# A change to a kernel

A Trainium2 kernel in raw Bass. Each change is traced through the code before it is run; then its result is given, and at the end why.

## The inputs

From the reference program:

~~~python
D_MODEL = 1024
BATCH = 1
SEQ = 512
DEPTH = 1
HEAD_DIM = 64
ATTN_SCALE = HEAD_DIM ** -0.5
SWA_Q_HEADS = 8
SWA_KV_HEADS = 2
SWA_GROUP = SWA_Q_HEADS // SWA_KV_HEADS
SWA_WINDOW = 128
SWA_BLOCK = 128
MOBA_HEADS = 8
MOBA_BLOCK = 256
MOBA_TOPK = 3
MOBA_Q_CHUNK = 32
NUM_BUCKETS = 32
MAX_EXACT = NUM_BUCKETS // 2
MAX_DISTANCE = 2048
N_ATTN_HEADS = SWA_Q_HEADS + MOBA_HEADS
SWA_Q_W = SWA_Q_HEADS * HEAD_DIM
SWA_KV_W = SWA_KV_HEADS * HEAD_DIM
MOBA_W = MOBA_HEADS * HEAD_DIM
N_BRANCHES = 2
IN_WIDTHS = (SWA_Q_W, SWA_KV_W, SWA_KV_W, MOBA_W, MOBA_W, MOBA_W, D_MODEL, D_MODEL)
IN_TOTAL = SWA_Q_W + 2 * SWA_KV_W + 3 * MOBA_W + N_BRANCHES * D_MODEL
D_FF = 4 * D_MODEL
N_MOD = 6
RMS_EPS = 1e-6
DEPTH_2 = 2
N_EVEN = (DEPTH_2 + 1) // 2
N_ODD = DEPTH_2 // 2
MIX_W = D_MODEL
A_WIDTH = MIX_W // 2
A_GROUPS = 8
A_GDIM = A_WIDTH // A_GROUPS
CHUNK = 128
B_WIDTH = MIX_W // 2
B_HEADS = 8
B_HDIM = B_WIDTH // B_HEADS
QBLOCK = 128
C_HEADS = 4
C_V = MIX_W // C_HEADS
def setup_inputs(seed=0):
    out = dict(first_inputs(seed))
    for name, value in second_inputs(seed + 1).items():
        if name != "x":
            out[name + "_2"] = value
    return out
def setup_inputs(seed=0):
    import zlib
    import numpy as np
    out = dict(_drawn_inputs(seed))
    spreads = {}
    factors = {'norm1_g': 7.591,
     'norm2_g': 2.879,
     'attn_sinks': 64.0,
     'sg_ln_g_2': 4.029,
     'sg_ln_b_2': 8.0,
     'sb_q_norm_g_2': 6.675,
     'sb_k_norm_g_2': 6.704,
     'od_conv_b_2': 8.0,
     'od_i_b_2': 64.0,
     'od_out_norm_g_2': 3.662}
    for name, (base, spread) in spreads.items():
        noise = np.random.default_rng([zlib.crc32(name.encode()), seed]).standard_normal(out[name].shape)
        drawn = base * np.exp(spread * noise) if base else spread * noise
        out[name] = jnp.asarray(drawn.astype(out[name].dtype))
    for name, factor in factors.items():
        out[name] = (out[name] * factor).astype(out[name].dtype)
    return out
~~~

## The kernel

This version passes the check below. Parts that the changes do not touch are left out, as marked.

~~~python
from contextlib import ExitStack
import numpy as np
import concourse.bass as bass
from concourse import mybir
P = 128
S = 512
KT = 8
F32 = mybir.dt.float32
F32R = mybir.dt.float32r
ALU = mybir.AluOpType
ACT = mybir.ActivationFunctionType
AX = mybir.AxisListType.X
NEG = -1.0e30
# ... lines 14 to 17 left out
COLS = {}
_at = 0
for _name, _n in (("ada_b", 48), ("norm1", 8), ("norm2", 8), ("final", 8), ("mix0", 8), ("mix1", 8),
                  ("mlp0", 8), ("mlp1", 8), ("sinks", 8), ("qn", 1), ("kn", 1), ("convw", 32), ("convb", 8),
                  ("ong", 8), ("ib", 1), ("fb", 1)):
    COLS[_name] = (_at, _at + _n)
    _at += _n
NPAR = _at
CC = {"ident": (0, 128), "ones": (128, 256), "bd": (256, 384), "U": (384, 512), "tri": (512, 640),
# ... lines 27 to 34 stand in the diff
        plan += [f, ("ada", 16 + 2 * n), ("ada", 17 + 2 * n)]
    plan += [("gb", n) for n in range(8)]
    plan += [("br", n) for n in range(8)] + [("wo", n) for n in range(8)]
    def mlp(tag):
# ... lines 39 to 53 left out
def build(nc, W, X, CV, PAR, CON, OH, LNG, LNB, SGB, SGW, RB, OUT):
    scr = nc.dram_tensor("bias_scratch", (16, 640), F32)
    plan = chunk_plan()
    engines = ("sync", "scalar", "vector", "gpsimd", "tensor")
    queue = {e: [] for e in engines}
    count, waited, sems = {}, {}, {}
    with ExitStack() as ctx:
        def sb(name, shape, dt=F32):
            return ctx.enter_context(nc.sbuf_tensor(name, shape, dt))
        def put(eng, fn, waits, sem, by=1):
            for t in waits:
                if t is not None and waited.get((eng, t[0]), 0) < t[1]:
                    waited[(eng, t[0])] = t[1]
                    queue[eng].append(("w", t))
            if sem is None:
                queue[eng].append(("i", fn, None, 0))
                return None
            if sem not in sems:
                sems[sem] = ctx.enter_context(nc.semaphore(sem))
            count[sem] = count.get(sem, 0) + by
            queue[eng].append(("i", fn, sem, by))
            return (sem, count[sem])
        def pe(fn, waits=(), sem=None):
            return put("tensor", fn, waits, sem)
        def act(fn, waits=(), sem="act"):
            return put("scalar", fn, waits, sem)
        def dve(fn, waits=(), sem="dve"):
            return put("vector", fn, waits, sem)
        def pool(fn, waits=(), sem="pool"):
            return put("gpsimd", fn, waits, sem)
        def dma(fn, sem, waits=(), eng="sync"):
            return put(eng, fn, waits, sem, 16)
# ... lines 86 to 89 left out
        XT = sb("XT", [P, KT, S])
        par = sb("par", [P, NPAR])
        con = sb("con", [P, NCON])
        mod = sb("mod", [P, 48])
        gs = sb("gs", [P, 24])
        TMP = sb("TMP", [P, 4, S])
        CSB = sb("CSB", [P, 1024])
        SQ = sb("SQ", [P, S])
# ... lines 98 to 100 left out
        bank_free = [()] * 8
        def ps(b, lo=0, hi=S):
            return PSB[b][:, lo:hi]
        def pc(name, j=0):
            return par[:, COLS[name][0] + j:COLS[name][0] + j + 1]
# ... lines 106 to 110 left out
            def take(self, *shape):
                n = 1
                for d in shape:
                    n *= d
                v = ARENA[:, self.at:self.at + n]
                self.at += n
                assert self.at <= ARENA_N, self.at
                if len(shape) == 2:
                    v = v.rearrange("p (a b) -> p a b", b=shape[1])
                if len(shape) == 3:
                    v = v.rearrange("p (a b c) -> p a b c", b=shape[1], c=shape[2])
                return v
        def r32(ap):
            return ap.bitcast(F32)
        nchunk = len(plan)
        split_ids = [i for i, (k, _) in enumerate(plan) if k != "ada"]
        split_no = {i: n for n, i in enumerate(split_ids)}
        raw_free = [None] * NRAW
        raw_tok = [None] * nchunk
# ... lines 130 to 136 stand in the diff
                state["dma"] += 1
                r = i % NRAW
                raw_tok[i] = dma(lambda e, i=i, r=r: e.dma_start(RAW[:, r, :], W[i]), f"raw{r}", [raw_free[r]])
        def release(i, tok):
# ... lines 141 to 157 left out
        def take(key):
            i = state["next"]
            assert plan[i] == key, (plan[i], key)
            state["next"] += 1
            while key[0] != "ada" and state["split"] <= split_no[i]:
# ... lines 163 to 169 stand in the diff
        WIDE, NARROW = (0, 1, 4, 5), (0, 1)
        ring = {"n": 0, "banks": WIDE}
        def gbank():
            b = ring["banks"][ring["n"] % len(ring["banks"])]
# ... lines 174 to 179 stand in the diff
                run.append((i, split_no[i] % NHL, gbank(), rhs, evac))
            end = []
            for k in range(KT):
                if k == 5 and mid is not None:
                    mid()
                for i, s, b, rhs, _ in run:
                    hi, lo, tok = rhs(k)
                    wh, wl = WH[:, s, 128 * k:128 * k + 128], WL[:, s, 128 * k:128 * k + 128]
                    pe(lambda e, b=b, wh=wh, hi=hi, k=k: e.matmul(ps(b), wh, hi, start=(k == 0), stop=False),
                       [hl_tok[i], tok, *(bank_free[b] if k == 0 else ())])
                    pe(lambda e, b=b, wh=wh, lo=lo: e.matmul(ps(b), wh, lo, start=False, stop=False))
                    t = pe(lambda e, b=b, wl=wl, hi=hi, k=k: e.matmul(ps(b), wl, hi, start=False, stop=(k == KT - 1)),
                           (), "mm" if k == KT - 1 else None)
                    if k == KT - 1:
                        hl_free[s] = t
                        end.append(t)
            if end_ is not None:
                split_ahead()
                end_()
            for (_, _, b, _, evac), t in zip(run, end):
                bank_free[b] = evac(b, t)
            split_ahead()
        def vgemm(tag, c0, rhs, banks, evac):
            def part(c):
# ... lines 204 to 209 stand in the diff
                for tt in range(4):
                    b = banks[tt]
                    for kk in range(2):
                        k = 2 * c + kk
                        hi, lo, tok = rhs(k)
                        h1, l1 = hi[:, 128 * tt:128 * tt + 128], lo[:, 128 * tt:128 * tt + 128]
                        wh, wl = WH[:, s, 512 * kk:512 * kk + 512], WL[:, s, 512 * kk:512 * kk + 512]
                        pe(lambda e, b=b, k=k, h1=h1, wh=wh: e.matmul(ps(b), h1, wh, start=(k == 0), stop=False),
                           [hl_tok[i], tok, *(bank_free[b] if k == 0 else ())])
                        pe(lambda e, b=b, h1=h1, wl=wl: e.matmul(ps(b), h1, wl, start=False, stop=False))
                        last = k == KT - 1
                        t = pe(lambda e, b=b, l1=l1, wh=wh, last=last: e.matmul(ps(b), l1, wh, start=False, stop=last),
                               (), "mm" if (tt == 3 and kk == 1) or last else None)
                    done.append(t)
                hl_free[s] = t
                if c == 3:
                    for tt in range(4):
                        bank_free[banks[tt]] = evac(tt, banks[tt], done[tt])
                split_ahead()
            return [lambda c=c: part(c) for c in range(4)]
        def ada(j):
            i = take(("ada", j))
            r = i % NRAW
            c0 = COLS["ada_b"][0] + j
# ... lines 234 to 238 left out
        tmp_free = [()] * 4
# ... lines 240 to 245 left out
        ident = cc("ident")
        sq_state = {"t": None, "free": None}
        def square_in(k, tok):
# ... lines 249 to 253 left out
            tq = act(lambda e: e.activation(TMP[:, j, :], XT[:, k, :], ACT.Square), [tok, *tmp_free[j]], "sq")
            sq_state["t"] = dve(lambda e: e.tensor_tensor(SQ[:], SQ[:], TMP[:, j, :], ALU.add), [tq, sq_state["t"]], "ssq")
            tmp_free[j] = (sq_state["t"],)
        def token_sums(tiles, b, c0):
            for tt in range(4):
                for n, (ap, tok) in enumerate(tiles):
                    t = pe(lambda e, tt=tt, ap=ap, n=n: e.matmul(PSB[b][:, c0 + tt:c0 + tt + 1],
                                                                 ap[:, 128 * tt:128 * tt + 128], ones1,
                                                                 start=(n == 0), stop=(n == len(tiles) - 1)),
                           [tok, t_con, *bank_free[b]], "ss" if tt == 3 and n == len(tiles) - 1 else None)
            return t
# ... lines 265 to 286 left out
        def fold(k, tok, g, dst, waits):
            hi, lo = dst[0][:, k, :], dst[1][:, k, :]
            t2 = act(lambda e: e.activation(hi, XT[:, k, :], ACT.Identity, scale=g(k)), [tok, *waits], "n_hi")
# ... lines 290 to 292 left out
        def folded(out, g, dst, waits, then):
            def f(k, tok):
                out[k] = fold(k, tok, g, dst, waits())
                then(k, tok)
            return f
        def norm_x(trs, g, shift, dst, gtok, after):
            out = []
            for k in range(KT):
                j = tmp()
                t1 = dve(lambda e, j=j, k=k: e.scalar_tensor_tensor(TMP[:, j, :], XT[:, k, :], g(k), ps(7),
# ... lines 303 to 313 left out
        def split_psum(dst, k, after):
            def f(b, t):
                hi, lo = dst[0][:, k, :], dst[1][:, k, :]
                t2 = act(lambda e: e.activation(hi, ps(b), ACT.Copy), [t, after], "o_hi")
                t3 = dve(lambda e: e.tensor_tensor(lo, ps(b), r32(hi), ALU.subtract), [t2], "o_lo")
# ... lines 319 to 333 left out
        def mlp(tag, rhs, dst, gcol, xtok, t_read, then, scaled):
            for blk in range(4):
                hid = [None] * KT
                jobs = []
                for n in range(8):
                    def ev(b, t, n=n):
                        j = tmp()
                        hi, lo = dst[0][:, n, :], dst[1][:, n, :]
                        if scaled:
                            t1 = dve(lambda e: e.scalar_tensor_tensor(TMP[:, j, :], ps(b), 0.0, SQ[:], ALU.max, ALU.mult),
                                     [t, RS["t"], *tmp_free[j]], "rr")
                            t2 = act(lambda e: e.activation(TMP[:, j, :], TMP[:, j, :], ACT.Square), [t1], "sqr")
                        else:
                            t1 = act(lambda e: e.activation(TMP[:, j, :], ps(b), ACT.Relu), [t, *tmp_free[j]], "relu")
                            t2 = dve(lambda e: e.tensor_tensor(TMP[:, j, :], TMP[:, j, :], TMP[:, j, :], ALU.mult),
                                     [t1], "sqr")
                        t3 = act(lambda e: e.activation(hi, TMP[:, j, :], ACT.Copy), [t2, t_read], "h_hi")
# ... lines 351 to 357 left out
                for job in jobs[2 if blk == 0 else 0:]:
                    gemm(job)
                mlp_in["t"] = ("mm", count["mm"])
                for n in range(8):
                    gemm(((tag + "o", 8 * blk + n), lambda k: hid[k],
                          add_x(n, gcol, xtok, then if blk == 3 else None)))
                t_read = ("mm", count["mm"])
            return t_read
        t_csb = dma(lambda e: e.dma_start(CSB[:], bass.AP(CV.tensor, CV.offset, [[0, P], [1, 1024]])), "d_c",
# ... lines 367 to 373 stand in the diff
        ohm = ar.take(640)
        rbt = ar.take(16)
        vbias = ar.take(640)
        t_oh = dma(lambda e: e.dma_start(oh[0:32, :], OH[0:32]), "d_oh", eng="scalar")
        t_oh = dma(lambda e: e.dma_start(ohm[0:16, :], OH[32:48]), "d_oh", eng="scalar")
# ... lines 379 to 388 stand in the diff
            ada(8 + k)
# ... lines 390 to 396 stand in the diff
        bank_free[6] = (t,)
        t = act(lambda e: e.activation(nrs, nrs, ACT.Sqrt), [t], "sqrt")
        t = dve(lambda e: e.reciprocal(nrs, nrs), [t], "rs")
# ... lines 400 to 417 stand in the diff
        def h1(k):
            return h1t[k]
        for n, (lo, hi) in enumerate(((0, 512), (512, 640))):
            t = pe(lambda e, lo=lo, hi=hi, n=n: e.matmul(PSB[2 + n][0:16, 0:hi - lo], rbt[0:32, :], oh[0:32, lo:hi],
                                                         start=True, stop=True), [t_oh], "vb")
            t_v = dve(lambda e, lo=lo, hi=hi, n=n: e.tensor_tensor(vbias[0:16, lo:hi], PSB[2 + n][0:16, 0:hi - lo],
                                                                   ohm[0:16, lo:hi], ALU.add), [t, t_oh], "vb_sb")
            bank_free[2 + n] = (t_v,)
        t_scr = dma(lambda e: e.dma_start(scr.ap(), vbias[0:16, :]), "d_scr", [t_v], eng="gpsimd")
        ar = Arena()
        QA = ar.take(4, S)
# ... lines 429 to 434 left out
        ER = ar.take(3, 1280)
        PT = ar.take(2, 1280)
# ... lines 437 to 442 left out
        tq = {}
        def keep(name, n, dst):
            def f(b, t):
                r = act(lambda e: e.activation(dst, ps(b), ACT.Copy), [t, t_arena, t_xs_end], "ev")
# ... lines 447 to 454 stand in the diff
            tq["va"] = act(lambda e: e.activation(TMP[:, j_va, :], ps(b), ACT.Copy), [t, *tmp_free[j_va]], "ev")
            return (tq["va"],)
        gemm((("va", 0), h1, ev_va))
        t_vb = [None] * 4
        def ev_vb(tt, b, t):
            t_vb[tt] = act(lambda e: e.activation(VB[:, tt, :], ps(b), ACT.Copy), [t, t_arena], "ev")
            return (t_vb[tt],)
        for part in vgemm("vb", 0, h1, [2, 3, 4, 5], ev_vb):
# ... lines 463 to 466 left out
        tmp_free[j_va] = (t,)
        t_va = act(lambda e: e.activation(VA.rearrange("p a b -> p (a b)"), ps(6), ACT.Copy), [t, t_arena], "ev")
        bank_free[6] = (t_va,)
# ... lines 470 to 476 left out
        pt_free = [()] * 2
        sm_free = [()] * 3
        hs = {}
# ... lines 480 to 485 left out
        def softmax_block(q, z, i, psap, width, t_T, t_mm, off, init, t_init):
            E = ER[:, z, off:off + width]
# ... lines 488 to 490 left out
            t2 = act(lambda e: e.activation(E, E, ACT.Exp, bias=mn, scale=-1.0, accum_out=sm[:, z, 8 + i:9 + i]),
                     [t1], "exp")
            return t1, t2
        def swa_a(h, q, z):
            c, r0 = h % 4, 64 * (h // 4)
            t_T = load_bias(h, q, 256)
            for i in range(4):
# ... lines 498 to 505 left out
                if i % 2:
                    for ii in (i - 1, i):
                        w2 = 128 if ii == 0 else 256
                        t1, t2 = softmax_block(q, z, ii, ps(b, 256 * (ii % 2), 256 * (ii % 2) + w2), w2, t_T, t,
# ... lines 510 to 513 left out
        def swa_n(h, q, z):
# ... lines 515 to 520 left out
            for i in range(4):
                w = 128 if i == 0 else 256
                E = ER[:, z, 256 * i:256 * i + w]
# ... lines 524 to 527 left out
        def swa_b(h, q, z):
            t_p = []
            for half in range(2):
                b = 4 + half
                for i in (2 * half, 2 * half + 1):
                    for jj in range(1 if i == 0 else 2):
                        c0 = 256 * (i % 2) + 128 * jj
                        src = ER[:, z, 256 * i + 128 * jj:256 * i + 128 * jj + 128]
                        last = i % 2 == 1 and jj == 1
# ... lines 537 to 539 left out
                    act(lambda e, b=b: e.activation(PT[:, q, 0:128], ps(b, 0, 128), ACT.Copy), [t, *pt_free[q]], "ptA")
                    r = act(lambda e, b=b: e.activation(PT[:, q, 256:512], ps(b, 256, 512), ACT.Copy), (), "ptA")
                else:
                    r = dve(lambda e, b=b: e.tensor_copy(PT[:, q, 512:1024], ps(b)), [t, *pt_free[q]], "ptD")
# ... lines 544 to 565 left out
        MOFF = [0, 128, 384, 768]
        OFF = [0, 512, 896, 1152]
        WID = [512, 384, 256, 128]
        def mb_a(h, q, z):
# ... lines 570 to 573 left out
            for i, (b, c0) in enumerate([(2, 0), (2, 128), (3, 0), (7, 0)]):
# ... lines 575 to 580 left out
                for ii in ([] if i == 0 else [0, 1] if i == 1 else [i]):
                    w2 = 128 * (ii + 1)
                    c2 = [0, 128, 0, 0][ii]
                    t1, t2 = softmax_block(q, z, ii, ps(b, c2, c2 + w2), w2, t_T, t, MOFF[ii], 3.0e38, None)
                    bank_free[b] = (t1,)
            tr_free[q] = (t1,)
            hs[("m", h)] = t2
        def mb_n(h, q, z):
            t = dve(lambda e: e.reciprocal(sm[:, z, 20:24], sm[:, z, 8:12]), [hs[("m", h)]], "dn")
            for i in range(4):
                E = ER[:, z, MOFF[i]:MOFF[i] + 128 * (i + 1)]
                t3 = dve(lambda e, i=i, E=E: e.tensor_scalar(E, E, sm[:, z, 20 + i:21 + i], None, ALU.mult),
# ... lines 593 to 617 stand in the diff
            for jb in range(4):
                t = pe(lambda e, jb=jb: e.matmul(PSB[b][r0:r0 + 64, 128 * jb:512], VB[:, jb, 64 * h:64 * h + 64],
                                                 PT[:, q, OFF[jb]:OFF[jb] + WID[jb]],
                                                 start=(jb == 0), stop=(jb == 3)),
                       [*hs[("m", h)], *t_vb, *(bank_free[b] if jb == 0 else ())], "pv" if jb == 3 else None)
            pt_free[q] = (t,)
# ... lines 624 to 643 left out
        side = [f_gemm(("qb", n), h1, keep("qb", n, QB[:, n, :])) for n in range(4)]
        side += [f_gemm(("kb", n), h1, keep("kb", n, KB[:, n, :])) for n in range(4)]
        side += [f_gemm(("ga", n), h1, keep_ga(n)) for n in range(8)]
        for n, f in enumerate(side):
            fill += [f, f_ada(16 + 2 * n)]
        steps = [("s", h) for h in (0, 4, 1, 5, 2, 6, 3, 7)] + [("m", h) for h in range(8)]
        stage_a = {"s": swa_a, "m": mb_a}
        stage_n = {"s": swa_n, "m": mb_n}
# ... lines 652 to 657 stand in the diff
        for n in range(len(steps) + 2):
            if n >= 2:
                stage(stage_b, n - 2)
            if 1 <= n <= len(steps):
# ... lines 662 to 667 stand in the diff
                b, t = stage(stage_c, n - 2)
                if kind == "s" and h >= 4:
                    close(B, att, b, t, h - 4, None)
                if kind == "m" and h % 2 == 1:
# ... lines 672 to 677 stand in the diff
        ar = Arena()
        GB = ar.take(8, S)
        for n in range(8):
            gemm((("gb", n), h1, ev_gate(GB[:, n, :], t_gb, n, [t_qk_end])))
            t_ga[n] = act(lambda e, n=n: e.activation(XT[:, n, :], XT[:, n, :], ACT.Sigmoid), [t_ga[n]], "sg")
        t_h1_end = ("mm", count["mm"])
        mrg = [None] * KT
        xtok = [None] * KT
        for n in range(8):
# ... lines 687 to 706 left out
            t1 = dve(lambda e, n=n, j=j, b=bb[0]: e.tensor_tensor(TMP[:, j, :], ps(b), XT[:, n, :], ALU.mult),
# ... lines 708 to 710 left out
            t2 = dve(lambda e, n=n, j2=j2, b=bb[1]: e.tensor_tensor(TMP[:, j2, :], ps(b), GB[:, n, :], ALU.mult),
                     [t, t_gb[n], *tmp_free[j2]], "mrg")
            bank_free[bb[1]] = (t2,)
            t3 = dve(lambda e, j=j, j2=j2: e.tensor_tensor(TMP[:, j, :], TMP[:, j, :], TMP[:, j2, :], ALU.add),
# ... lines 715 to 773 left out
        ar = Arena()
# ... lines 775 to 777 left out
        MX = ar.take(4, S)
# ... lines 779 to 788 left out
        t_old = [("mrg", count["mrg"]), t_pv_end, t_qk_end]
        def bcast(ap, n):
            return bass.AP(ap.tensor, ap.offset, [ap.ap[0], [0, n], ap.ap[1]])
        tq = {}
# ... lines 793 to 891 left out
        bank_free[6] = (xtok[7],)
# ... lines 893 to 898 left out
        def spatial():
            for gp in range(4):
                b = gbank()
                for tt in range(4):
                    for g in (2 * gp, 2 * gp + 1):
                        r0 = 64 * (g % 2)
                        last = tt == 3 and g % 2 == 1
# ... lines 906 to 914 left out
        def ev_u(n):
            def f(b, t):
# ... lines 917 to 919 left out
                t2 = dve(lambda e: e.tensor_tensor(TMP[:, j, :], TMP[:, j, :], MX[:, n, :], ALU.mult),
                         [t1, t_mx[n]], "um")
                hi, lo = A[0][:, n, :], A[1][:, n, :]
                t3 = act(lambda e: e.activation(hi, TMP[:, j, :], ACT.Copy), [t2, t_mlp_end], "n_hi")
                t4 = dve(lambda e: e.tensor_tensor(lo, TMP[:, j, :], r32(hi), ALU.subtract), [t3], "n_lo")
                tmp_free[j] = (t4,)
                y[n] = (hi, lo, t4)
                return (t0,)
            return f
        spatial()
# ... lines 930 to 935 stand in the diff
        PIECES = [(0, 512), (512, 1024), (1024, 1280)]
        z_free = [(), (), (t_spg, *t_mx)]
        st_ring = {"n": 0}
# ... lines 939 to 946 left out
        def st_a(h, q, z):
            c, r0 = h // 2, 64 * (h % 2)
            Z, L = ZR[z], SP[:, q, :]
# ... lines 950 to 966 left out
        def st_b(h, q, z):
            Z, L = ZR[z], SP[:, q, :]
            U, ON = cc("U"), cc("ones")
# ... lines 970 to 973 left out
            for part, (lo, hi) in zip(parts, PIECES):
# ... lines 975 to 980 left out
                td = dve(lambda e, b=b, lo=lo, hi=hi: e.tensor_tensor(Z[:, lo:hi], Z[:, lo:hi], ps(b, 0, hi - lo),
                                                                      ALU.subtract), [t], "zd")
                if lo == 0:
                    ts = diag_select(Z, td, NEG)
# ... lines 985 to 998 left out
        for n in range(10):
# ... lines 1000 to 1004 left out
            if n >= 2:
                b, t = st_c(n - 2, n % 2, (n - 2) % 3)
                if n % 2 == 1:
# ... lines 1008 to 1020 stand in the diff
        def h5(k):
            return h5t[k]
        ar = Arena()
# ... lines 1024 to 1033 stand in the diff
        cs8 = ar.take(2, 32)
        at0 = ar.at
        CT = ar.take(2, 516)
        ar.at = at0
        WR = ar.take(2, 1280)
        t = pool(lambda e: e.memset(CT[:, 0, 0:3], 0.0), t_old, "pad")
        t_pad = pool(lambda e: e.memset(CT[:, 1, 0:3], 0.0), (), "pad")
        li, fx, t2r = LI[0:4, :], FX[0:4, :], T2[0:4, :]
        def ev_gates(b, t):
            t1 = dve(lambda e: e.tensor_tensor(li, PSB[b][0:4, :], SQ[0:4, :], ALU.mult), [t, RS["t"], *t_old], "rr")
# ... lines 1044 to 1047 left out
        def gates():
# ... lines 1049 to 1056 left out
            t = dve(lambda e: e.tensor_tensor(t2r, t2r, fx, ALU.add), [t], "gt")
            one = cc("ones")[0:4, :]
            ones512 = bass.AP(one.tensor, one.offset, [one.ap[0], [0, S]])
            t = dve(lambda e: e.tensor_tensor_scan(fx, ones512, t2r, 0.0, ALU.mult, ALU.subtract), [t, t_con], "gt")
            t = dve(lambda e: e.tensor_tensor(li, li, fx, ALU.subtract), [t], "gt")
            t = dve(lambda e: e.tensor_tensor_scan(t2r, li, li, 0.0, ALU.max, ALU.max), [t], "gt")
            t = dve(lambda e: e.scalar_tensor_tensor(fx, fx, -1.0, t2r, ALU.mult, ALU.subtract), [t], "gt")
# ... lines 1064 to 1069 stand in the diff
                j = tmp()
                tc = dve(lambda e: e.tensor_tensor(CT[:, q, 3:515], ps(b), SQ[:], ALU.mult),
# ... lines 1072 to 1090 stand in the diff
                r = act(lambda e, n=RS["n"]: e.activation(VO[:, tt, 512 * half:512 * half + 512], ps(b), ACT.Identity,
                                                          scale=n[:, tt:tt + 1]), [t, RS["tn"], *t_old], "ev")
                t_vo[half][tt] = r
# ... lines 1094 to 1100 stand in the diff
        def og(n):
            def f(b, t):
                o = OG[:, n % 4, :]
                t = dve(lambda e: e.tensor_tensor(o, ps(b), SQ[:], ALU.mult), [t, RS["t"], *og_free[n % 4], *t_old], "rr")
                t_og[n] = act(lambda e: e.activation(o, o, ACT.Sigmoid), [t], "sg")
                return (t,)
# ... lines 1107 to 1144 stand in the diff
            ts = hs[("w", h)]
            W = WR[:, q, :]
            sq_t = []
            for e_, b in ((0, 5), (1, 7)):
                for i in range(4):
                    l = VO[:, i, 256 * h + 128 * e_:256 * h + 128 * e_ + 128]
                    t = pe(lambda e, b=b, i=i, l=l: e.matmul(
                        ps(b, 128 * i, 512), l, W[:, OFF[i]:OFF[i] + WID[i]], start=(i == 0), stop=(i == 3)),
                        [ts, *t_vo[0], *(t_vo[1] if h >= 2 else ()), *(bank_free[b] if i == 0 else ())],
                        "nd" if i == 3 else None)
                j = tmp()
                tc = act(lambda e, e_=e_, b=b: e.activation(HT[:, e_, :], ps(b), ACT.Copy), [t, *ht_free["t"]], "num")
                tq_ = act(lambda e, j=j, b=b: e.activation(TMP[:, j, :], ps(b), ACT.Square), [*tmp_free[j]], "sq")
                bank_free[b] = (tq_,)
                sq_t.append((j, tq_, tc))
            for tt in range(4):
                for i in range(tt + 1):
                    w = W[:, OFF[i] + 128 * (tt - i):OFF[i] + 128 * (tt - i) + 128]
                    t = pe(lambda e, tt=tt, i=i, w=w: e.matmul(PSB[6][:, tt:tt + 1], w, ones1, start=(i == 0),
# ... lines 1164 to 1169 stand in the diff
            c = cs8[:, q, :]
            em = emc.rearrange("p (a b) -> p a b", b=4)[:, :, h]
            t = dve(lambda e: e.tensor_copy(c[:, 0:8], PSB[6][:, 0:8]), [t, *cs_free[q]], "hd")
            bank_free[6] = (t,)
            t = dve(lambda e: e.scalar_tensor_tensor(c[:, 8:12], c[:, 0:4], -1.0, c[:, 0:4], ALU.mult, ALU.max), [t], "hd")
            t = dve(lambda e: e.tensor_tensor(c[:, 8:12], c[:, 8:12], em, ALU.max), [t, t_em], "hd")
            t = dve(lambda e: e.reciprocal(c[:, 12:16], c[:, 8:12]), [t], "hd")
            t = dve(lambda e: e.tensor_tensor(c[:, 16:20], c[:, 4:8], c[:, 12:16], ALU.mult), [t], "hd")
            t = dve(lambda e: e.tensor_tensor(c[:, 16:20], c[:, 16:20], c[:, 12:16], ALU.mult), [t], "hd")
            t = dve(lambda e: e.tensor_scalar(c[:, 16:20], c[:, 16:20], 1.0 / 256, EPS, ALU.mult, ALU.add), [t], "hd")
            t = act(lambda e: e.activation(c[:, 16:20], c[:, 16:20], ACT.Sqrt), [t], "sqrt")
            t = dve(lambda e: e.reciprocal(c[:, 16:20], c[:, 16:20]), [t], "hd")
            t = dve(lambda e: e.tensor_tensor(c[:, 20:24], c[:, 16:20], c[:, 12:16], ALU.mult), [t], "hd")
            hs[("f", h)] = (t, sq_t[0][2], sq_t[1][2])
        ht_free = {"t": ()}
        def ml_c(h, q):
            t, *t_num = hs[("f", h)]
            tf = spread(cs8[:, q, 20:24], t, 4)
            cs_free[q] = (tf,)
            for e_ in range(2):
                k = 2 * h + e_
                j = tmp()
                t1 = dve(lambda e, k=k, e_=e_, j=j: e.scalar_tensor_tensor(
                    TMP[:, j, :], HT[:, e_, :], pc("ong", k), ps(4), ALU.mult, ALU.mult),
                    [tf, t_num[e_], *tmp_free[j]], "hn")
                t2 = dve(lambda e, k=k, j=j: e.tensor_tensor(TMP[:, j, :], TMP[:, j, :], OG[:, k % 4, :], ALU.mult),
                         [t1, t_og[k]], "hn")
                og_free[k % 4] = (t2,)
                hi, lo = A[0][:, k, :], A[1][:, k, :]
                t3 = act(lambda e, j=j, hi=hi: e.activation(hi, TMP[:, j, :], ACT.Copy), [t2, t_mlp_end], "n_hi")
                t4 = dve(lambda e, j=j, hi=hi, lo=lo: e.tensor_tensor(lo, TMP[:, j, :], r32(hi), ALU.subtract),
                         [t3], "n_lo")
                tmp_free[j] = (t4,)
                y[k] = (hi, lo, t4)
            bank_free[4] = (t1,)
            ht_free["t"] = (t1,)
# ... lines 1206 to 1213 stand in the diff
                t = pe(lambda e, i=i, b=b, c0=c0, src=src: e.transpose(
                    PSB[b][:, c0 + 4 * i:c0 + 4 * i + 4], src[0:4, 128 * i:128 * i + 128], con[0:4, 0:4]),
                    [hs["rows"], t_con, *bank_free[b]], "tr" if i == 3 and c0 else None)
# ... lines 1217 to 1252 stand in the diff
        put("sync", None, [("d_out", count["d_out"])], None)
        block = ctx.enter_context(nc.Block())
        def program(name):
            def body(eng):
                for item in queue[name]:
                    if item[0] == "w":
                        eng.wait_ge(sems[item[1][0]], item[1][1])
# ... lines 1260 to 1269 left out
def constants():
    con = np.zeros((P, NCON), np.float32)
# ... lines 1272 to 1291 left out
def kernel(**inputs):
# ... lines 1293 to 1299 left out
    win, ada = v["w_in"][0], v["ada_w"][0]
# ... lines 1301 to 1314 left out
    plan = chunk_plan()
    W = np.empty((len(plan), 128, 1024), np.float32)
# ... lines 1317 to 1345 left out
    con, oh = constants()
# ... lines 1347 to 1364 left out
~~~

## The check

Each version is built for the chip and then run in the instruction-level simulator with its race detector on. The run must end, and the outputs must be finite and agree with the reference within bounds. A version can fail by a data race, a semaphore race, a deadlock, NaN or inf, wrong values, a read of memory that it has not written, or a refusal by the build. The simulator fills memory that was never written with NaN and refuses most reads of bytes that still belong to an earlier tile.

## Change 1, to the kernel above

~~~diff
--- before.py
+++ after.py
@@ -27,8 +27,8 @@
       "cmask": (640, 768), "sel": (768, 1280)}
 NCON = 1280
 def chunk_plan():
-    plan = [("qa", 0), ("qa", 1), ("qa", 2)] + [("ada", j + d) for j in range(8) for d in (8, 0)]
-    plan += [("qa", 3), ("ka", 0), ("va", 0)]
+    plan = [("qa", 0), ("qa", 1)] + [("ada", j + d) for j in range(8) for d in (8, 0)]
+    plan += [("qa", 2), ("qa", 3), ("ka", 0), ("va", 0)]
     plan += [("vb", c) for c in range(4)]
     for n, f in enumerate([("qb", n) for n in range(4)] + [("kb", n) for n in range(4)]
                           + [("ga", n) for n in range(8)]):
@@ -130,7 +130,7 @@
         released = [False] * nchunk
         hl_free = [None] * NHL
         hl_tok = [None] * nchunk
-        state = {"dma": 0, "split": 0, "next": 0}
+        state = {"dma": 0, "split": 0, "next": 0, "late": False}
         def load_ahead():
             while state["dma"] < nchunk and (state["dma"] < NRAW or released[state["dma"] - NRAW]):
                 i = state["dma"]
@@ -163,7 +163,9 @@
                 assert split_ids[state["split"]] < state["dma"]
                 split_next()
             return i
-        def split_ahead():
+        def split_ahead(late=False):
+            if state["late"] != late:
+                return
             done = sum(1 for i in split_ids if i < state["next"])
             while state["split"] < min(done + NHL, len(split_ids)) and split_ids[state["split"]] < state["dma"]:
                 split_next()
@@ -174,6 +176,7 @@
             ring["n"] += 1
             return b
         def gemm(*jobs, mid=None, end_=None):
+            split_ahead(True)
             run = []
             for key, rhs, evac in jobs:
                 i = key if isinstance(key, int) else take(key)
@@ -204,6 +207,7 @@
                 nonlocal banks
                 if banks is None:
                     banks = [gbank() for _ in range(4)]
+                split_ahead(True)
                 i = take((tag, c0 + c))
                 s = split_no[i] % NHL
                 done = []
@@ -367,7 +371,8 @@
                     eng="scalar")
         load_ahead()
         t_par = dma(lambda e: e.dma_start(par[:], PAR), "d_par", eng="scalar")
-        t_x = dma(lambda e: e.dma_start(XT[:].rearrange("p k s -> p (k s)"), X), "d_x", eng="scalar")
+        t_x0 = [dma(lambda e, k=k: e.dma_start(XT[:, k:k + 2, :].rearrange("p k s -> p (k s)"), X[:, S * k:S * k + 2 * S]),
+                    f"d_in{k}", eng="scalar") for k in range(0, KT, 2)]
         t_con = dma(lambda e: e.dma_start(con[:], CON), "d_con", eng="scalar")
         ar = Arena()
         oh = ar.take(640)
@@ -379,10 +384,9 @@
         t_oh = dma(lambda e: e.dma_start(rbt[0:32, :], RB), "d_oh", eng="scalar")
         t_cs = act(lambda e: e.activation(CSB[:], CSB[:], ACT.Silu), [t_csb], "cs")
         A, B = RA
-        qa_at = [take(("qa", n)) for n in range(3)]
+        qa_at = [take(("qa", n)) for n in range(2)]
         xs, xn = (ARENA[:, o:o + 4096].rearrange("p (a b) -> p a b", b=S) for o in (2560, 9216))
-        sq = [act(lambda e, k=k: e.activation(xs[:, k, :], XT[:, k, :], ACT.Square), [t_x], "sq") for k in range(KT)]
-        t = t_xs_end = token_sums([(xs[:, k, :], sq[k]) for k in range(KT)], 6, 0)
+        sq = [act(lambda e, k=k: e.activation(xs[:, k, :], XT[:, k, :], ACT.Square), [t_x0[k // 2]], "sq") for k in range(KT)]
         n1 = COLS["norm1"][0]
         t_m, h1t = [None] * KT, [None] * KT
         def scale_shift(k):
@@ -390,7 +394,12 @@
             t = ada(k)
             t_m[k] = dve(lambda e: e.scalar_tensor_tensor(gs[:, 8 + k:9 + k], mod[:, 8 + k:9 + k], 1.0,
                                                           par[:, n1 + k:n1 + k + 1], ALU.add, ALU.mult), [t], "g1")
-        scale_shift(0)
+        t = sq[0]
+        for k in range(1, KT):
+            t = dve(lambda e, k=k: e.tensor_tensor(xs[:, 0, :], xs[:, 0, :], xs[:, k, :], ALU.add), [t, sq[k]], "ssq")
+            if k == 3:
+                scale_shift(0)
+        t = t_xs_end = token_sums([(xs[:, 0, :], t)], 6, 0)
         scale_shift(1)
         nrs = NS[:, 7, 0:4]
         t = dve(lambda e: e.tensor_scalar(nrs, PSB[6][:, 0:4], 1.0 / 1024, EPS, ALU.mult, ALU.add), [t], "rs")
@@ -400,18 +409,24 @@
         t = spread(nrs, t, 7)
         t_r = act(lambda e: e.activation(SQ[:], ps(7), ACT.Copy), [t], "rb")
         bank_free[7] = (t_r,)
+        los = []
+        def low(k, j, hi, lo, t):
+            t = pool(lambda e: e.tensor_tensor(lo, TMP[:, j, :], r32(hi), ALU.subtract), [t], "h1_lo")
+            tmp_free[j] = (t,)
+            h1t[k] = (hi, lo, t)
         for k in range(KT):
             if 1 <= k < KT - 1:
                 scale_shift(k + 1)
-            tn = pool(lambda e, k=k: e.tensor_tensor(xn[:, k, :], XT[:, k, :], SQ[:], ALU.mult), [t_r, t_x], "xn")
+            tn = pool(lambda e, k=k: e.tensor_tensor(xn[:, k, :], XT[:, k, :], SQ[:], ALU.mult), [t_r, t_x0[k // 2]], "xn")
             j = tmp()
             hi, lo = A[0][:, k, :], A[1][:, k, :]
             t1 = act(lambda e, k=k, j=j: e.activation(TMP[:, j, :], xn[:, k, :], ACT.Identity, scale=gs[:, 8 + k:9 + k],
                                                       bias=mod[:, k:k + 1]), [tn, t_m[k], *tmp_free[j]], "nrm")
             t2 = act(lambda e, j=j, hi=hi: e.activation(hi, TMP[:, j, :], ACT.Copy), [t1], "n_hi")
-            t3 = dve(lambda e, j=j, hi=hi, lo=lo: e.tensor_tensor(lo, TMP[:, j, :], r32(hi), ALU.subtract), [t2], "n_lo")
-            tmp_free[j] = (t3,)
-            h1t[k] = (hi, lo, t3)
+            los.append((k, j, hi, lo, t2))
+            if k:
+                low(*los.pop(0))
+        low(*los.pop(0))
         t_xn_end = t1
         t_xread = tn
         sq_state["free"] = tn
@@ -447,8 +462,9 @@
                 tq[(name, n)] = r
                 return (r,)
             return f
-        gemm(*((qa_at[n], h1, keep("qa", n, QA[:, n, :])) for n in range(3)))
-        gemm((("qa", 3), h1, keep("qa", 3, QA[:, 3, :])))
+        gemm(*((qa_at[n], h1, keep("qa", n, QA[:, n, :])) for n in range(2)))
+        for n in (2, 3):
+            gemm((("qa", n), h1, keep("qa", n, QA[:, n, :])))
         gemm((("ka", 0), h1, keep("ka", 0, KA[:, 0, :])))
         j_va = tmp()
         def ev_va(b, t):
@@ -593,25 +609,26 @@
                          [t], "pn")
             sm_free[z] = (t3,)
             hs[("m", h)] = t3
+        def turn(h, q, z, b, group, eng):
+            pieces = [(i, jb) for jb in group for i in range(jb, 4)]
+            for m, (i, jb) in enumerate(pieces):
+                src = ER[:, z, MOFF[i] + 128 * jb:MOFF[i] + 128 * jb + 128]
+                t = pe(lambda e, m=m, src=src: e.transpose(ps(b, 128 * m, 128 * m + 128), src, ident),
+                       [hs[("m", h)], t_con, *bank_free[b]], "tr" if m == len(pieces) - 1 else None)
+            w = 128 * len(pieces)
+            dst = PT[:, q, OFF[group[0]]:OFF[group[0]] + w]
+            if eng is dve:
+                r = dve(lambda e: e.tensor_copy(dst, ps(b, 0, w)), [t, *pt_free[q]], "ptD")
+            else:
+                r = act(lambda e: e.activation(dst, ps(b, 0, w), ACT.Copy), [t, *pt_free[q]], "ptA")
+            bank_free[b] = (r,)
+            return t, r
         def mb_b(h, q, z):
-            tps = []
-            for n, (grp, b) in enumerate((((0,), 4), ((1,), 5), ((2, 3), 4))):
-                pieces = [(i, jb) for jb in grp for i in range(jb, 4)]
-                for m, (i, jb) in enumerate(pieces):
-                    src = ER[:, z, MOFF[i] + 128 * jb:MOFF[i] + 128 * jb + 128]
-                    t = pe(lambda e, m=m, src=src, b=b: e.transpose(ps(b, 128 * m, 128 * m + 128), src, ident),
-                           [hs[("m", h)], t_con, *bank_free[b]], "tr" if m == len(pieces) - 1 else None)
-                w = 128 * len(pieces)
-                dst = PT[:, q, OFF[grp[0]]:OFF[grp[0]] + w]
-                if n == 1:
-                    r = dve(lambda e, dst=dst, b=b, w=w: e.tensor_copy(dst, ps(b, 0, w)), [t, *pt_free[q]], "ptD")
-                else:
-                    r = act(lambda e, dst=dst, b=b, w=w: e.activation(dst, ps(b, 0, w), ACT.Copy),
-                            [t, *pt_free[q]], "ptA")
-                bank_free[b] = (r,)
-                tps.append(r)
+            hs[("p", h)] = [turn(h, q, z, 4, (0,), act)[1], turn(h, q, z, 5, (1,), dve)[1]]
+        def mb_b2(h, q, z):
+            t, r = turn(h, q, z, 4, (2, 3), act)
             er_free[z] = (t,)
-            hs[("m", h)] = tps
+            hs[("m", h)] = hs[("p", h)] + [r]
         def mb_c(h, q, z):
             r0 = 64 * (h % 2)
             b = 6
@@ -652,6 +669,7 @@
         stage_b = {"s": swa_b, "m": mb_b}
         stage_c = {"s": swa_c, "m": mb_c}
         ring["banks"] = NARROW
+        state["late"] = True
         def stage(fns, n):
             kind, h = steps[n]
             return fns[kind](h, n % 2, n % 3)
@@ -662,6 +680,8 @@
                 stage(stage_n, n - 1)
             if n < len(steps):
                 stage(stage_a, n)
+            if n >= 2 and steps[n - 2][0] == "m":
+                stage({"m": mb_b2}, n - 2)
             filler(2)
             if n >= 2:
                 kind, h = steps[n - 2]
@@ -672,6 +692,8 @@
                     close(B, att, b, t, 4 + h // 2, None)
         filler(len(fill))
         ring["banks"] = WIDE
+        state["late"] = False
+        split_ahead()
         t_mod = t_ada[-1]
         t_qk_end = ("qk", count["qk"])
         t_pv_end = ("pv", count["pv"])
@@ -930,6 +952,7 @@
         t_spg = ("spg", count["spg"])
         t = head_norm(3)
         ring["banks"] = NARROW
+        state["late"] = True
         fill += vgemm("ev", 0, h3, WIDE, ev_ve) + [f_gemm(("eu", n), h3, ev_u(n)) for n in range(4)]
         fill[0:1] = [fill[0], lambda t=t: head_apply(3, t)]
         LATE = {0: (512, 384), 2: (896, 128), 1: (1024, 256)}
@@ -1008,13 +1031,15 @@
                     close(A, y, b, t, 4 + (n - 2) // 2, t_mlp_end)
         filler(len(fill))
         ring["banks"] = WIDE
+        state["late"] = False
+        split_ahead()
         t_h3_end = ("mm", count["mm"])
         t_old = [("pv", count["pv"]), ("qk", count["qk"]), ("um", count["um"])]
         h4t, h5t, h6t = [None] * KT, [None] * KT, [None] * KT
         ewo = [(("ewo", n), lambda k: y[k],
                 add_x(n, None, xtok, folded(h4t, par_g("mlp0"), B, lambda: (t_par, t_h3_end), square_in))) for n in range(8)]
-        gemm(*ewo[0:3])
-        for n in range(3, 8):
+        gemm(*ewo[0:2])
+        for n in range(2, 8):
             gemm(ewo[n])
         t_mlp_end = mlp("m1", lambda k: h4t[k], A, None, xtok, ("mm", count["mm"]),
                         folded(h5t, par_g("mix1"), B, lambda: (mlp_in["t"],), square_in), True)
@@ -1024,10 +1049,9 @@
         QK = ar.take(8, S)
         VO = ar.take(4, 1024)
         OG = ar.take(4, S)
-        NMB = ar.take(2, S)
+        NMB = ar.take(4, S)
         HT = ar.take(2, S)
-        LI = ar.take(S)
-        FX = ar.take(S)
+        LI, FX = CSB[:, 0:512], CSB[:, 512:1024]
         T2 = ar.take(S)
         acol = ar.take(16)
         emc = ar.take(16)
@@ -1064,6 +1088,7 @@
             hs["rows"] = dve(lambda e: e.tensor_scalar(t2r, t2r, -1.0, None, ALU.mult), [t], "gt")
         tq = {}
         ct_free = [()] * 2
+        conv_at = {}
         def ev_conv(n):
             def f(b, t):
                 q = n // 4
@@ -1072,19 +1097,24 @@
                          [t, t_pad, RS["t"], *ct_free[q], *t_old], "rr")
                 t = act(lambda e: e.activation(TMP[:, j, :], CT[:, q, 3:515], ACT.Identity, scale=pc("convw", 4 * n + 3),
                                                bias=pc("convb", n)), [tc, *tmp_free[j]], "cv0")
-                for d in range(3):
-                    t = dve(lambda e, d=d: e.scalar_tensor_tensor(TMP[:, j, :], CT[:, q, d:d + S], pc("convw", 4 * n + d),
-                                                                  TMP[:, j, :], ALU.mult, ALU.add), [t], "cv")
-                ct_free[q] = (t,)
-                t = act(lambda e: e.activation(QK[:, n, :], TMP[:, j, :], ACT.Silu), [t], "silu")
-                tmp_free[j] = (t,)
-                tq[n] = t
+                conv_at[n] = (j, t)
                 return (tc,)
             return f
+        def conv(n):
+            q = n // 4
+            j, t = conv_at[n]
+            for d in range(3):
+                t = dve(lambda e, d=d: e.scalar_tensor_tensor(TMP[:, j, :], CT[:, q, d:d + S], pc("convw", 4 * n + d),
+                                                              TMP[:, j, :], ALU.mult, ALU.add), [t], "cv")
+            ct_free[q] = (t,)
+            tq[n] = act(lambda e: e.activation(QK[:, n, :], TMP[:, j, :], ACT.Silu), [t], "silu")
+            tmp_free[j] = (tq[n],)
         gemm((("og8", 0), h5, ev_gates), (("oqk", 0), h5, ev_conv(0)), mid=sums, end_=bring)
+        last = 0
         for n in (4, 1, 5, 2, 6, 3, 7):
             gemm((("oqk", n), h5, ev_conv(n)))
-        t_cv_end = ("cv", count["cv"])
+            conv(last)
+            last = n
         t_vo = [[None] * 4, [None] * 4]
         def ev_vo(half):
             def f(tt, b, t):
@@ -1094,7 +1124,7 @@
                 return (r,)
             return f
         w_free = [()] * 2
-        nm_free = [()] * 2
+        t_nm = [None] * 4
         cs_free = [()] * 2
         og_free = [()] * 4
         t_og = [None] * 8
@@ -1107,38 +1137,31 @@
             gemm((("oo", n), h5, f))
         def ml_a(h, q):
             W = WR[:, q, :]
-            sel = con[0:4, CC["sel"][0] + 128 * h:CC["sel"][0] + 128 * h + 128]
-            b = 6
-            t = pe(lambda e, b=b: e.matmul(ps(b), sel, T2[0:4, :], start=True, stop=True),
-                   [hs["rows"], t_con, *bank_free[b]], "bc")
-            t_nm = act(lambda e, b=b: e.activation(NMB[:, q, :], ps(b), ACT.Copy), [t, *nm_free[q]], "nm")
-            bank_free[b] = (t_nm,)
             j = tmp()
             dm = TMP[:, j, :].rearrange("p (a b) -> p a b", a=4)
-            nv = NMB[:, q, :].rearrange("p (a b) -> p a b", a=4)
+            nv = NMB[:, h, :].rearrange("p (a b) -> p a b", a=4)
             t_dm = dve(lambda e: e.tensor_tensor(dm, nv, bcast(cc("cmask"), 4), ALU.add),
-                       [t_nm, t_con, *tmp_free[j]], "dm")
+                       [t_nm[h], t_con, *tmp_free[j]], "dm")
             for i in range(4):
                 ac = acol[:, 4 * i + h:4 * i + h + 1]
                 t_w = act(lambda e, i=i, ac=ac: e.activation(W[:, OFF[i]:OFF[i] + 128], TMP[:, j, 128 * i:128 * i + 128],
                                                              ACT.Exp, bias=ac), [t_dm, t_ac, t_cv_end, *w_free[q]], "wx")
                 if i < 3:
                     t_w = act(lambda e, i=i, ac=ac: e.activation(W[:, OFF[i] + 128:OFF[i] + WID[i]],
-                                                                 NMB[:, q, 128 * (i + 1):512], ACT.Exp, bias=ac), (), "wx")
+                                                                 NMB[:, h, 128 * (i + 1):512], ACT.Exp, bias=ac), (), "wx")
             tmp_free[j] = (t_w,)
-            nm_free[q] = (t_w,)
-            b3 = 4
             for i in range(4):
-                b = (2, 3, b3, b3)[i]
-                c0 = 256 if i == 3 else 0
+                b = (2, 3, 6, 6)[i]
+                c0 = (0, 0, 64, 320)[i]
                 t = pe(lambda e, i=i, b=b, c0=c0: e.matmul(
                     ps(b, c0, c0 + WID[i]), QK[:, 4 + h, 128 * i:128 * i + 128], QK[:, h, 128 * i:512],
                     start=True, stop=True), [tq[h], tq[4 + h], *(bank_free[b] if i < 3 else ())],
                     "qk" if i != 2 else None)
                 if i != 2:
                     lo, hi = ((0, 512), (512, 896), (896, 1280))[min(i, 2)]
-                    ts = dve(lambda e, b=b, lo=lo, hi=hi: e.scalar_tensor_tensor(
-                        W[:, lo:hi], ps(b, 0, hi - lo), 128.0 ** -0.5, W[:, lo:hi], ALU.mult, ALU.mult), [t, t_w], "sw")
+                    c0 = 64 if i == 3 else 0
+                    ts = dve(lambda e, b=b, lo=lo, hi=hi, c0=c0: e.scalar_tensor_tensor(
+                        W[:, lo:hi], ps(b, c0, c0 + hi - lo), 128.0 ** -0.5, W[:, lo:hi], ALU.mult, ALU.mult), [t, t_w], "sw")
                     bank_free[b] = (ts,)
             hs[("w", h)] = ts
         def ml_b(h, q):
@@ -1164,6 +1187,9 @@
                                                                stop=(i == tt)),
                            [t_con, *(bank_free[6] if tt == 0 else ())], "nd" if tt == 3 and i == 3 else None)
             w_free[q] = (t,)
+            hs[("n", h)] = sq_t
+        def ml_b2(h, q):
+            sq_t = hs[("n", h)]
             t = token_sums([(TMP[:, j, :], tok) for j, tok, _ in sq_t], 6, 4)
             for j, _, _ in sq_t:
                 tmp_free[j] = (t,)
@@ -1206,8 +1232,12 @@
         def vo(half):
             for part in vgemm("ov", 4 * half, h5, None, ev_vo(half)):
                 part()
+        v0 = vgemm("ov", 0, h5, None, ev_vo(0))
+        v0[0]()
+        conv(last)
         gates()
-        vo(0)
+        for part in v0[1:]:
+            part()
         b = gbank()
         for i in range(4):
             for c0, src in ((0, LI), (16, FX)):
@@ -1217,36 +1247,37 @@
         t_ac = dve(lambda e, b=b: e.tensor_copy(acol, PSB[b][:, 0:16]), [t], "ac")
         t_em = act(lambda e, b=b: e.activation(emc, PSB[b][:, 16:32], ACT.Exp), [t, t_ac], "em")
         bank_free[b] = (t_ac, t_em)
+        for h in range(4):
+            b = gbank()
+            t = pe(lambda e, b=b, h=h: e.matmul(ps(b), con[0:4, CC["sel"][0] + 128 * h:CC["sel"][0] + 128 * h + 128],
+                                                T2[0:4, :], start=True, stop=True), [hs["rows"], t_con, *bank_free[b]], "bc")
+            t_nm[h] = act(lambda e, b=b, h=h: e.activation(NMB[:, h, :], ps(b), ACT.Copy), [t, *t_old], "nm")
+            bank_free[b] = (t_nm[h],)
+        t_cv_end = ("cv", count["cv"])
         ml_a(0, 0)
-        vo(1)
+        for part in vgemm("ov", 4, h5, None, ev_vo(1)):
+            part()
         ml_a(1, 1)
         ring["banks"] = NARROW
-        og(0)
-        ml_b(0, 0)
-        og(1)
-        ml_c(0, 0)
-        ml_a(2, 0)
-        og(2)
-        ml_b(1, 1)
-        og(3)
-        ml_c(1, 1)
-        ml_a(3, 1)
-        og(4)
-        ml_b(2, 0)
-        og(5)
-        ml_c(2, 0)
-        ml_b(3, 1)
-        og(6)
-        og(7)
-        ml_c(3, 1)
+        state["late"] = True
+        for h in range(4):
+            ml_b(h, h % 2)
+            og(2 * h)
+            ml_b2(h, h % 2)
+            og(2 * h + 1)
+            ml_c(h, h % 2)
+            if h < 2:
+                ml_a(h + 2, h % 2)
+        state["late"] = False
         ring["banks"] = WIDE
+        split_ahead()
         t_h5_end = ("mm", count["mm"])
         def store_x(k, tok):
             dma(lambda e: e.dma_start(OUT[:, S * k:S * k + S], XT[:, k, :]), "d_out", [tok])
         owo = [(("owo", n), lambda k: y[k], add_x(n, None, xtok, folded(h6t, par_g("mlp1"), B, lambda: (t_h5_end,), square_in)))
                for n in range(8)]
-        gemm(*owo[0:3])
-        for n in range(3, 8):
+        gemm(*owo[0:2])
+        for n in range(2, 8):
             gemm(owo[n])
         mlp("m2", lambda k: h6t[k], A, None, xtok, ("mm", count["mm"]), store_x, True)
         assert state["next"] == nchunk
~~~

### Trace

**Step 1. Hunks.**
- `chunk_plan`, `qa_at`: two "qa" chunks precede "ada"; qa 2 and 3 follow.
- `state["late"]`, `split_ahead(late)`: in four phases the splits move to the start of `gemm` and `part`.
- X load: four DMAs on `d_in0/2/4/6`; `sq` and `xn` wait on `t_x0[k // 2]`.
- Squares are summed on DVE into `xs[:, 0, :]` ("ssq"); one `token_sums`, bank 6.
- `low`: `lo` moves to GpSimd ("h1_lo"), one trip late.
- `turn`, `mb_b`, `mb_b2`: banks 4, 5, `PT`, `er_free`, `hs`.
- `ewo`/`owo`: the first group is of 2.
- `NMB` has 4 rows; `LI`, `FX` move to `CSB`.
- `conv` is deferred one gemm; `t_cv_end` moves.
- `ml_a`: the `sel` matmul is hoisted; pieces 2 and 3 move to bank 6, columns 64 and 320.
- `ml_b2` is split off; the tail becomes a loop over h.

**Step 2. Plan and late splits.** Takes run qa0, qa1, ada (8+k, k) for k = 0..7, qa2, qa3, ka, as in the plan. Can `split_ahead(True)` overwrite a live weight slot? At the start of a gemm, `done` counts finished chunks. The split reaches at most `done + NHL - 1`, whose slot belonged to chunk `done - 1`, with `hl_free[s]` already set. The first `gemm` with pre-taken `qa_at` has `late` False, so the call returns. `split_next` is left out.

**Step 3. X load and sums.** `X[:, S*k : S*k + 2S]` for k = 0, 2, 4, 6 covers 0..4096, each DMA with its own semaphore at 16. `sq[k]` waits on its piece. The add chain waits `[t, sq[k]]`, giving "ssq" 1..7, and `token_sums` waits on 7. `scale_shift` has its own local `t`. `t_xs_end` is the PE read, which follows every DVE read of `xs`; `keep` waits on it.

**Step 4. `low`.** `tmp()` is left out; `tmp_free` has 4 entries. Trip k takes a slot whose last user was trip k−4. `low(k−4)` ran in trip k−3, so `tmp_free[j]` is current. After the loop `los` holds k = 7, and the last pop sets `h1t[7]`. All operands are in SBUF, so GpSimd may reach them. The Pool order is xn0, xn1, low0, xn2, and so on. low0 waits on ACT's `n_hi`, which depends only on xn0 and earlier DVE work, so no cycle forms. Does Pool write `lo` as float32r? The dtype of `A` is left out, and the Trainium skill does not say whether GpSimd may write that dtype.

**Step 5. `mb_b2`.** In trip n the order is `mb_b(n−2)`, `stage_n(n−1)`, `stage_a(n)`, `mb_b2(n−2)`, `mb_c(n−2)`. `er_free[(n−2)%3]` is next needed by `stage_a(n+1)`, which comes after `mb_b2`. `hs[("m", h)]` stays the token `t3` until `mb_b2` ends. The transposes wait on `bank_free[4]`, the ACT copy of group (0,). Group (2,3) has 3 pieces, w = 384, destination `PT[896:1280]`. `mb_a` uses banks 2, 3 and 7, and fillers use NARROW (0, 1). Bank 4 is untouched in between.

**Step 6. Space and `CSB`.** `NMB` adds 1024 columns and `LI`, `FX` remove 1024, so the Arena total is unchanged. `li` is written in `ev_gates`, long after the `filler(2)` calls drained the last `ada` into `t_mod`. Other users of `CSB` would be in lines left out.

**Step 7. Deferred `conv`.** Is `CT[q]` rewritten before the deferred taps read it? Order: ev0(q0), ev4(q1), conv0, ev1(q0), conv4, ev5(q1), conv1, and so on to ev7, conv3, then conv7 after `v0[0]()`. Each ev of q follows the conv of the previous user of q, so `ct_free[q]` is set. Each TMP slot is held across one later `tmp()` only. `conv(last)` precedes `gates()`. `t_cv_end` is read after conv7 and guards `WR` over `CT`. ACT's "cv0" reads precede the "cv" chain.

**Step 8. Hoisted `NMB`.** Four `gbank()` calls use WIDE banks, each waiting on `bank_free[b]`, including `(t_ac, t_em)`. Each row is written once, so dropping `nm_free` is safe. The `wx` read of `NMB[:, h, ...]` follows `t_dm`, which waits on `t_nm[h]`.

**Step 9. Bank 6 in `ml_a`.** Piece 2 has width 256 and fills columns 64..320. Piece 3 has width 128 and fills 320..448. DVE reads `ps(6, 64, 448)`, 384 columns, into `W[896:1280]`. Both matmuls are single groups. The Trainium skill, "PSUM — Partial Sum Buffer", states that a first matmul clears bits and not data, so piece 2 survives. Piece 2 waits on `bank_free[6]`, and `bank_free[6] = (ts,)` follows.

**Step 10. Tail loop, bank 6.** Order: ml_a(0), ml_a(1), then for h = 0: ml_b, og0, ml_b2, og1, ml_c, ml_a(2).
- ml_b(0) columns 0..3 wait on `bank_free[6]`, which is `ts` of ml_a(1).
- ml_b2 writes columns 4..7. No other engine touches bank 6 in between, because `og` uses banks 0 and 1.
- The copy of 0..8 sets `bank_free[6]`, and ml_a(2) waits on it.
- ml_b(1) waits on `ts` of ml_a(2).
- h = 3: ml_b(3) waits on the copy from ml_b2(2).

The denominators are four groups in one bank, each closed before the next starts.

**Step 11. Tail loop, SBUF.** ml_a(h+2) waits on `w_free[q]` from ml_b(h). `HT` is written in ml_b(h) after `ht_free` from ml_c(h−1). `og(2h)` uses slot 2h%4, with `og_free` set by ml_c(h−2). `t_og[2h]` and `t_og[2h+1]` exist before ml_c(h).

Can the two `sq_t` TMP slots be taken before ml_b2 sets `tmp_free`? Only `og(2h)` lies between them, and its evac takes no `tmp()` in the printed lines. `cs_free[q]` comes from ml_c(h−2). Every engine, not only PE, waits only on tokens emitted earlier in program order, so no deadlock can form.

**Step 12. Forecast.** No printed line shows an unordered access, a stale token or a wrong index. The riskiest new access is the matmul into `ps(6, 64, 320)` while bank 6 carries the head sums. It is closed by `*(bank_free[b] if i < 3 else ())` together with `bank_free[6] = (t,)` after the copy. Remaining doubt lies in unprinted code: the dtype of `lo` on GpSimd, other users of `CSB`, and `tmp()`. The version is expected to pass.

Verdict before the run: it passes the check (chance of passing: 70 in 100).

### Result

The version passed the check.

## Why change 1 passed

A near version failed with a data race:

~~~text
PsumBankConflict: PSUM bank conflict (core 0): DVE READ(ps6) and the earlier PE WRITE(ps6) both use PSUM bank 6, partitions 0-31, and nothing orders them: the earlier instruction is PE instruction #6042 and engine DVE is only synchronized with PE instructions through #6026.
Prior Instruction I-12760 :  PE Matmult out=[dt.float32@ps6_set+3:[[512, 128], [1, 1]]] in=[dt.float32@con_set+128:[[1280, 128], [1, 1]], dt.float32@ARENA_set+14688:[[17056, 128], [1, 128]]] start_tensor_calc=False stop_tensor_calc=False tile_size=(128, 128) tile_position=(0, 0) 
[cut]
~~~

From that version to this one:

~~~diff
--- before.py
+++ after.py
@@ -1126,5 +1126,4 @@
         w_free = [()] * 2
         t_nm = [None] * 4
-        qk6_free = {"t": bank_free[6]}
         cs_free = [()] * 2
         og_free = [()] * 4
@@ -1157,5 +1156,5 @@
                 t = pe(lambda e, i=i, b=b, c0=c0: e.matmul(
                     ps(b, c0, c0 + WID[i]), QK[:, 4 + h, 128 * i:128 * i + 128], QK[:, h, 128 * i:512],
-                    start=True, stop=True), [tq[h], tq[4 + h], *(bank_free[b] if i < 2 else qk6_free["t"])],
+                    start=True, stop=True), [tq[h], tq[4 + h], *(bank_free[b] if i < 3 else ())],
                     "qk" if i != 2 else None)
                 if i != 2:
@@ -1164,8 +1163,5 @@
                     ts = dve(lambda e, b=b, lo=lo, hi=hi, c0=c0: e.scalar_tensor_tensor(
                         W[:, lo:hi], ps(b, c0, c0 + hi - lo), 128.0 ** -0.5, W[:, lo:hi], ALU.mult, ALU.mult), [t, t_w], "sw")
-                    if i < 2:
-                        bank_free[b] = (ts,)
-                    else:
-                        qk6_free["t"] = (ts,)
+                    bank_free[b] = (ts,)
             hs[("w", h)] = ts
         def ml_b(h, q):
~~~

The riskiest place is PSUM bank 6, which the change makes hold both the head sums (columns 0..7) and score pieces 2 and 3 (columns 64..448). The Trainium skill, "PSUM — Partial Sum Buffer", gives the rule: two engines collide on one bank and quadrant even at disjoint columns, so guards go by bank. The code keeps one token for the bank. `bank_free[b] = (ts,)` after the DVE read of `ps(6, 64, 448)` makes the column-0 matmul in `ml_b` wait through `*(bank_free[6] if tt == 0 else ())`. In the other direction, piece 2 waits through `*(bank_free[b] if i < 3 else ())` on the copy of `PSB[6][:, 0:8]`.

The near version kept `ts` in `qk6_free["t"]`, so `ml_b` no longer waited on it. The message's PE write is `ps6_set+3`, one column, from `con_set+128` (ones), start and stop both false: a middle matmul of the `tt == 3` group in `ml_b`. The DVE instruction is cut, but the numbers fix it: #6042 lies 16 PE instructions after #6026, which matches the 8 matmuls into banks 5 and 7, the 6 for `tt` 0 to 2 and the first 2 for `tt == 3`. So #6026 is the last score matmul before `ml_b`. The copy of `PSB[6][:, 0:8]` waits on the later `token_sums`, so the read is the `scalar_tensor_tensor` of the preceding `ml_a`, which waits only on `[t, t_w]`. Before the change these pieces used bank 4. On the chip that overlap would raise `PSUM_COLLISION` (not run); the simulator pass settles nothing there.

The trace in hindsight. Steps 9 and 10 decided it: the `bank_free[6]` chain, notably the waits of `ml_b` on `ts` of the preceding `ml_a`. Step 12 ranked the opposite direction first; the message names a PE write from `ml_b`.

Step 1, "in four phases the splits move", is false: the diff sets `state["late"] = True` in three places. The miscount did not affect the verdict. 

Steps 2, 4, 6 and 11 rested on left-out lines (`split_next`, `tmp()`, dtype of `A`, `CSB` users). The result settles them for the build and simulator: Pool's `lo` write was accepted and no race or stale read appeared.

To carry over. When a change moves a matmul output into a PSUM bank and quadrant already used at other columns, check that the PE writes and the DVE or ACT reads of both uses are ordered against each other, in both directions.
